# A change to a kernel

A Trainium2 kernel in raw Bass. Each change is traced through the code before it is run; then its result is given, and at the end why.

## The inputs

From the reference program:

~~~python
D_MODEL = 1024
BATCH = 1
SEQ = 256
DEPTH = 2
DEC_BATCH = 8
DEC_SEQ = 8
PAST_LEN = 2048
PAGE_SIZE = 128
HEAD_DIM = 64
ROPE_THETA = 10000.0
NORM_EPS = 1e-6
A_GROUPS = ((128, 1), (512, 4), (2048, 16))
A_HEADS_PER_GROUP = 4
A_HEADS = A_HEADS_PER_GROUP * 3
A_WIDTH = A_HEADS * HEAD_DIM
A_OUT = A_HEADS_PER_GROUP * HEAD_DIM
B_WIDTH = D_MODEL // 2
CONV_W = 3
C_HEADS = 8
C_KV_HEADS = 2
C_WIDTH = C_HEADS * HEAD_DIM
IDX_HEADS = 8
IDX_DIM = 64
TOPK_MAX = 256
Q_BLOCK = 128
D_FF = 2 * D_MODEL
IN_SPLITS = (A_WIDTH, A_WIDTH, A_WIDTH, B_WIDTH, B_WIDTH, B_WIDTH, C_WIDTH,
             C_KV_HEADS * HEAD_DIM, C_KV_HEADS * HEAD_DIM, IDX_HEADS * IDX_DIM, IDX_DIM, IDX_HEADS)
D_IN = 3 * A_WIDTH + 3 * B_WIDTH + C_WIDTH + 2 * C_KV_HEADS * HEAD_DIM + IDX_HEADS * IDX_DIM + IDX_DIM + IDX_HEADS
kernel_name = "hybrid_dilated_conv_dsa_macaron_step"
~~~

The reference program's inputs, by name, type and shape:

~~~text
x_prompt: float32 [1, 256, 1024]
x_sample: float32 [8, 8, 1024]
cache_c_kv: float32 [2, 160, 128, 2, 2, 64]
cache_c_idx: float32 [2, 160, 128, 64]
cache_a_kv0: float32 [2, 8, 128, 2, 4, 64]
cache_a_kv1: float32 [2, 8, 512, 2, 4, 64]
cache_a_kv2: float32 [2, 8, 2048, 2, 4, 64]
state_conv: float32 [2, 8, 2, 512]
page_table: int32 [8, 16]
ffn1_norm: float32 [2, 1024]
ffn1_wg: float32 [2, 1024, 2048]
ffn1_wu: float32 [2, 1024, 2048]
ffn1_wd: float32 [2, 2048, 1024]
mix_norm: float32 [2, 1024]
w_in: float32 [2, 1024, 5192]
q_norm_a: float32 [2, 64]
k_norm_a: float32 [2, 64]
q_norm_c: float32 [2, 64]
k_norm_c: float32 [2, 64]
conv_w: float32 [2, 3, 512]
w_branch_a: float32 [2, 256, 1024]
w_branch_b: float32 [2, 512, 1024]
w_branch_c: float32 [2, 512, 1024]
w_gate: float32 [2, 1024, 3072]
w_out: float32 [2, 1024, 1024]
ffn2_norm: float32 [2, 1024]
ffn2_wg: float32 [2, 1024, 2048]
ffn2_wu: float32 [2, 1024, 2048]
ffn2_wd: float32 [2, 2048, 1024]
~~~

## The kernel

This version passes the check below. Parts that the changes do not touch are left out, as marked.

~~~python
from contextlib import ExitStack
import concourse.bass as bass
from concourse import mybir
F32 = mybir.dt.float32
BF16 = mybir.dt.bfloat16
I32 = mybir.dt.int32
ALU = mybir.AluOpType
ACT = mybir.ActivationFunctionType
AX = mybir.AxisListType
P = 128
DEPTH = 2
D = 1024
KD = D // P
FF = 2048
KF = FF // P
NPROMPT, NB, NT = 256, 8, 8
NSAMP = NB * NT
T = NPROMPT + NSAMP
TILES = ((0, 128), (128, 128), (256, NSAMP))
HD = 64
SCALE = HD ** -0.5
EPS = 1e-6
PAST, PAGE, NPAGES, NPOOL = 2048, 128, 16, 160
TOPK_PROMPT, TOPK_SAMPLE = 64, 256
# ... lines 25 to 29 left out
A_TILES = 13
B_W = 512
QA, KA, VA, BU, BB, BC, QC, KC, QI, KI = 0, 768, 1536, 2304, 2816, 3328, 3840, 4352, 4608, 5120
TOKEN_UNITS = (("qi", 0), ("qi", 1), ("ki", 0), ("kc", 0), ("qc", 0), ("qc", 1),
               ("ka", 0), ("ka", 1), ("ka", 2), ("va", 0), ("va", 1), ("va", 2),
               ("qa", 0), ("qa", 1), ("qa", 2))
TURNED = [n for n, u in enumerate(TOKEN_UNITS) if u[0] != "va"]
IDX_UNITS = 3
# ... lines 38 to 46 left out
    at = 0
# ... lines 48 to 53 left out
NCB = _columns(CB, ("ident", 128), ("hide", 128), ("dilated", 2 * 3 * 256), ("cached", A_TILES * P),
               ("window", 3 * 120), ("rows", NB * 64))
PROMPT_JOBS = ([("a", j, hp, m) for j in range(2) for hp in range(2) for m in range(2)]
# ... lines 57 to 62 stand in the diff
        self.sem, self.per_layer, self.prime = sem, per_layer, prime
    def at(self, l, n):
        return l * self.per_layer + (n + self.prime)
class Steps:
    def __init__(self, eng, count, l):
        self.eng, self.count, self.n = eng, count, 0
        self.base = l * count.per_layer
# ... lines 70 to 75 left out
        self.base = self.base + i * each
    def end(self, times):
        assert self.n - self.start == self.each, ("steps in the loop", self.n - self.start)
        self.base = self.outer
        self.n = self.start + self.each * times
def unit_order(q):
    return sum(1 for x in range(q + 1) if x % SLOTS == q % SLOTS and x not in PADS)
SLOT_UNITS = [sum(1 for x in range(LAYER) if x % SLOTS == s and x not in PADS) for s in range(SLOTS)]
def trunk_step(nc, a, out):
    ctx = ExitStack()
    with ctx:
        def sb(name, cols, dt=F32, rows=P):
            return ctx.enter_context(nc.sbuf_tensor(name, [rows, cols], dt))
        def count(name, per_layer, prime=0):
# ... lines 90 to 103 stand in the diff
        y = sb("y", 3 * 256)
        uh = sb("uh", 4 * 258)
        us = sb("us", 4 * NB * 10)
# ... lines 107 to 114 stand in the diff
        aT = sb("aT", 2 * T)
        cT = sb("cT", 4 * T)
        cf = sb("cf", NCF)
        cb = sb("cb", NCB, BF16)
        ones = sb("ones", P)
# ... lines 120 to 125 stand in the diff
        wcol = sb("wcol", 4)
# ... lines 127 to 132 left out
        pages = sb("pages", P, I32, 1)
        ps = ctx.enter_context(nc.psum_tensor("ps", [P, 8 * 512], F32))
# ... lines 135 to 139 left out
            return cb[0:rows, at:at + n]
# ... lines 141 to 146 stand in the diff
        workP = kT[:, 1024:1536]
        scoreP = kT[:, 1536:2048]
# ... lines 149 to 155 stand in the diff
        branch = kbuf[:, 0:KD * T].rearrange("p (k t) -> p k t", k=KD)
        term = [pT[:, 0:T], pT[:, T:2 * T]]
# ... lines 158 to 167 left out
        vc3 = vc[:, :].rearrange("p (m c) -> p m c", m=3)
        z3, zt3, y3 = (v[:, :].rearrange("p (m c) -> p m c", m=3) for v in (z, zt, y))
        uh3 = uh[:, :].rearrange("p (c t) -> p c t", c=4)
        us4 = us[:, :].rearrange("p (c b t) -> p c b t", c=4, b=NB)
# ... lines 172 to 174 left out
        dil4 = cbf("dilated").rearrange("p (m g k) -> p m g k", m=2, g=3)
# ... lines 176 to 182 stand in the diff
        x_in = count("x_in", 0)
# ... lines 184 to 199 stand in the diff
        down_ready = count("down_ready", 3 * KD)
# ... lines 201 to 209 left out
        v_out = count("v_out", 16 * 8)
# ... lines 211 to 231 left out
        chosenP = count("chosenP", 1)
        chosenS = count("chosenS", 1)
        pj_scores = count("pj_scores", NPJ)
        pj_max = count("pj_max", NPJ)
        pj_exp = count("pj_exp", NPJ)
        pj_probs = count("pj_probs", NPJ)
        pj_turned = count("pj_turned", NPJ)
        pj_pT = count("pj_pT", NPJ)
        pj_out = count("pj_out", NPJ)
        pj_done = count("pj_done", NPJ)
        ak_in = count("ak_in", 16 * 3 * NB)
        av_in = count("av_in", 16 * 3 * NB)
        c_in = [count(f"c_in{e}", 16 * NPAGES * NB // 2) for e in range(2)]
        sj_q = count("sj_q", SAMPLE_JOBS)
        sj_kturned = count("sj_kturned", 4 * SAMPLE_JOBS, 1)
        sj_kT = count("sj_kT", 4 * SAMPLE_JOBS)
        sj_scores = count("sj_scores", 5 * SAMPLE_JOBS)
# ... lines 249 to 254 left out
        sj_out = count("sj_out", SAMPLE_JOBS, 1)
# ... lines 256 to 266 left out
        def alone(eng):
            eng.sem_inc(stood_alone.sem, 1)
        def load_index_pages(eng, l, e, i):
            dst = kip[e].rearrange("p (n b d) -> p n b d", n=NPAGES, b=2)
            for b2 in range(2):
                for n in range(NPAGES):
                    pg = eng.value_load(pages[0:1, bass.ds(i * 64 + (2 * e + b2) * NPAGES + n, 1)],
# ... lines 274 to 287 stand in the diff
            return r[:, 0:2 * per * n].rearrange("p (k n) -> p k n", n=n)[:, per * i:per * i + per, :]
        @block.sync
        def _(sp):
            for c in primed:
                sp.sem_inc(c.sem, c.prime)
            sp.dma_start(cf[:, :], a["const_f32"]).then_inc(consts_in.sem, 16)
            sp.dma_start(cb[:, :], a["const_bf16"]).then_inc(consts_in.sem, 16)
            sp.dma_start(xrows[:, 0:2, :], a["x_prompt"].rearrange("o (m p) c -> p (o m) c", p=P)).then_inc(x_in.sem, 16)
# ... lines 296 to 298 left out
            with sp.Fori(0, DEPTH) as l:
# ... lines 300 to 378 left out
                sp.wait_ge(ip_ready.sem, ip_ready.at(l, 16))
                alone(sp)
                load_a(0, 0, kbuf3, ak_in)
                with sp.Fori(0, NB - 1) as b:
                    sp.wait_ge(sj_kturned.sem, sj_kturned.at(l, 4) + b * 4)
                    alone(sp)
# ... lines 385 to 393 stand in the diff
            for m, (t0, rows) in enumerate(TILES):
                sp.wait_ge(y_rows.sem, m + 1)
                dst = out["y_prompt"][0, t0:t0 + P, :] if m < 2 else out["y_sample"].rearrange("b t c -> (b t) c")
                sp.dma_start(dst, yrows[0:rows, m, :]).then_inc(y_out.sem, 16)
            sp.wait_ge(y_out.sem, 16 * 3)
        @block.gpsimd
        def _(pool):
            pool.wait_ge(consts_in.sem, 48)
            with pool.Fori(0, DEPTH) as l:
# ... lines 403 to 414 left out
                for e in range(2):
# ... lines 416 to 422 stand in the diff
            mm, tr = nc.tensor.matmul, nc.tensor.transpose
# ... lines 424 to 435 stand in the diff
                    while q + n in PADS:
# ... lines 437 to 441 left out
                    pe.wait_ge(s.sem, s.at(l, 32 * unit_order(q)) + i * 64)
# ... lines 443 to 461 stand in the diff
                                pe.wait_ge(hid_ready.sem, hid_ready.at(l, f * KF + 2 * v + e - 1) + 8 * i)
                                for u in range(2):
# ... lines 464 to 470 stand in the diff
                                        used(q)
                    pe.wait_ge(hid_ready.sem, hid_ready.at(l, (f + 1) * KF))
                    project_out(2 * f, q0 + 16, KF, P, hid3)
                def project_out(n, q0, k, width, rhs):
                    per = width // P
                    for c in range(KD):
# ... lines 477 to 479 left out
                        if c >= 2:
                            pe.wait_ge(x_ready.sem, x_ready.at(l, n * KD + c - 1))
                        last = block_of(4 + c % 2, tiles(q, k, width), rhs, k, (c % per) * P)
# ... lines 483 to 488 stand in the diff
                    cols = 72 if kind == "ki" else 256
                    w = tiles(q, KD, cols)
                    arrived(q)
                    if n >= 2:
                        pe.wait_ge(z_ready.sem, z_ready.at(l, n - 1))
# ... lines 494 to 499 stand in the diff
                def turn(s):
                    kind, i = TOKEN_UNITS[TURNED[s]]
                    pe.wait_ge(y_ready.sem, y_ready.at(l, s + 1))
                    if s >= 1:
                        pe.wait_ge(t_ready.sem, t_ready.at(l, s))
                    for j in range(1 if kind in ("ki", "kc") else 2):
                        for m, (t0, rows) in enumerate(TILES):
                            last = tr(bank(4 + j, rows, at=t0), y3[0:rows, m, j * P:(j + 1) * P], ident[0:rows, 0:rows])
                    last.then_inc(y_turned.sem, 1)
# ... lines 509 to 545 left out
                def index_prompt():
                    for i in range(16):
# ... lines 548 to 550 left out
                        lo = (hh % 2) * 64
                        mm(bank(4 + i % 4, 256), qiT[lo:lo + 64, hh // 2, m * P:(m + 1) * P], kiT[lo:lo + 64, 0:256],
                           start=True, stop=True).then_inc(ip_ready.sem, 1)
                def conv_units():
                    pe.wait_ge(z_ready.sem, z_ready.at(l, len(TOKEN_UNITS)))
                    for c in range(12):
# ... lines 557 to 562 stand in the diff
                            pe.wait_ge(b_taken.sem, b_taken.at(l, c - 7))
                        last = block_of(c % 4, tiles(q, KD, 256), h3, KD, (c % 2) * P)
                        last.then_inc(b_ready.sem, 1)
                        if c % 2:
                            used(q)
                    pe.wait_ge(tail_ready.sem, tail_ready.at(l, 1))
                    for c in range(4):
                        last = tr(bank(6, P, 18, at=c * P), tail[:, c * 18:(c + 1) * 18], ident)
                    last.then_inc(tail_turned.sem, 1)
                def prompt_scores(n):
# ... lines 573 to 578 stand in the diff
                        q, k = ((qaT3[lo:lo + 64, 2 * g + j, m * P:(m + 1) * P], kaT3[lo:lo + 64, 2 * g + j, 0:nk])
                                if kind == "a" else (qcT3[lo:lo + 64, j, m * P:(m + 1) * P], kcT[lo:lo + 64, 0:nk]))
                        dst = bank(b, nk, at=g * 256)
                        mm(dst, q, k, start=True, stop=False)
                        if kind == "a":
                            last = mm(dst, cbf("ident"), dil4[:, m, g, 0:nk], start=False, stop=True)
# ... lines 585 to 599 stand in the diff
                    lo = e * 64
                    for i in range(parts * nt):
# ... lines 602 to 615 stand in the diff
                            pe.wait_ge(c_in[e].sem, c_in[e].at(l, 256 - e * 128) + b * 128)
                            alone(pe)
                        def keys_turn(c):
                            if kind == "a":
                                t0, n_, g = A_CHUNKS[c]
                                for j in range(2):
                                    for n in range(n_):
# ... lines 623 to 629 stand in the diff
                            if c == 0:
# ... lines 631 to 659 left out
                        scores(1)
# ... lines 661 to 668 stand in the diff
                            last = tr(ps[:, 2048 + n * rows:2048 + (n + 1) * rows], probs[lo:lo + rows, n * P:(n + 1) * P],
                                      ident[lo:lo + rows, lo:lo + rows])
                        last.then_inc(sj_turned.sem, 1)
                        pe.wait_ge(sj_pT.sem, sj_pT.at(l, j0 + 1) + b)
                        pe.wait_ge(sj_done.sem, sj_done.at(l, j0) + b)
                        if kind == "a":
                            pe.wait_ge(av_in.sem, av_in.at(l, 48) + b * 48)
                            for j in range(2):
                                for n in range(nt):
                                    v = (vbuf3[:, n, j * P:(j + 1) * P] if n < A_TILES
                                         else va3[:, 2, (n - A_TILES) * 256 + j * P:(n - A_TILES) * 256 + (j + 1) * P])
                                    last = mm(bank(3, 16, at=j * 16), v, pT[:, n * 32 + j * 16:n * 32 + (j + 1) * 16],
# ... lines 681 to 698 stand in the diff
                    for src, k, width, units in ((aT3, 2, 1024, 1), (None, KD, 256, 4), (bT3, 4, 512, 2), (None, KD, 256, 4),
# ... lines 700 to 711 left out
                    pe.wait_ge(m_added.sem, m_added.at(l, 24))
# ... lines 713 to 724 stand in the diff
                        turn(n - 1)
# ... lines 726 to 730 left out
                for n in range(IDX_UNITS, len(TOKEN_UNITS)):
                    token_unit(n)
# ... lines 733 to 750 stand in the diff
                pe.wait_ge(chosenS.sem, chosenS.at(l, 1))
# ... lines 752 to 757 left out
            pe.wait_ge(x_ready.sem, x_ready.at(DEPTH - 1, 3 * KD))
# ... lines 759 to 765 left out
        def _(act):
# ... lines 767 to 781 stand in the diff
                        for e in range(2):
# ... lines 783 to 788 stand in the diff
                    s = sum(1 for t in TURNED if t < n)
# ... lines 790 to 792 left out
                    two = bank(b).rearrange("p (m c) -> p m c", m=2)[:, :, 0:cols]
                    if kind == "va":
                        copy(va3[:, 0:2, i * 256:(i + 1) * 256], two)
                        copy(va3[0:NSAMP, 2, i * 256:(i + 1) * 256], rest).then_inc(z_ready.sem, 1)
# ... lines 797 to 840 left out
                def turn(s):
                    kind, i = TOKEN_UNITS[TURNED[s]]
                    act.wait_ge(y_turned.sem, y_turned.at(l, s + 1))
                    dst = {"qi": lambda j: qiT[:, 2 * i + j, :], "ki": lambda j: kiT, "kc": lambda j: kcT[:, :],
                           "qc": lambda j: qcT3[:, 2 * i + j, :], "ka": lambda j: kaT3[:, 2 * i + j, :],
                           "qa": lambda j: qaT3[:, 2 * i + j, :]}[kind]
                    for j in range(1 if kind in ("ki", "kc") else 2):
                        last = copy(dst(j), bank(4 + j, T))
                    last.then_inc(t_ready.sem, 1)
                    if kind == "ki":
                        act.dma_start(out["p_c_idx"][bass.ds(l, 1), 0].rearrange("o (m p) d -> p (o m) d", p=P),
                                      y3[:, 0:2, 0:HD]).then_inc(k_out.sem, 16)
                        act.dma_start(out["s_c_idx"][bass.ds(l, 1)].rearrange("o b t d -> (o b t) d"),
                                      y3[0:NSAMP, 2, 0:HD]).then_inc(k_out.sem, 16)
                    if kind == "kc":
                        act.dma_start(out["p_c_kv"][bass.ds(l, 1), 0, :, 0].rearrange("o (m p) g d -> p (o m) (g d)", p=P),
                                      y3[:, 0:2, 0:P]).then_inc(k_out.sem, 16)
                        act.dma_start(out["s_c_kv"][bass.ds(l, 1), :, :, 0].rearrange("o b t g d -> (o b t) (g d)"),
                                      y3[0:NSAMP, 2, 0:P]).then_inc(k_out.sem, 16)
                    if kind == "ka":
                        out_rows(i, 0, y3, 0, k_out)
                def pair(i, e):
                    def keys(c):
                        act.wait_ge(ki_turned.sem, ki_turned.at(l, 4 * e + c + 1) + 8 * i)
                        copy(kT[:, (c % 2) * 512:(c % 2) * 512 + 512], bank(4 + c % 2)).then_inc(ki_ready.sem, 1)
                    def rectify(c):
                        n = 512 if c < 4 else NSAMP
                        act.wait_ge(is_ready.sem, is_ready.at(l, 5 * e + c + 1) + 10 * i)
                        fn(relu[c % 2][:, 0:n], bank(6 + c % 2, n), ACT.Relu, scale=SCALE).then_inc(relu_ready.sem, 1)
                    for c in range(6):
                        if c < 4:
                            keys(c)
# ... lines 873 to 880 stand in the diff
                    token_unit(n)
# ... lines 882 to 907 left out
                def prompt_exp(n):
# ... lines 909 to 912 left out
                    fn(probs[:, base:base + parts * nk].rearrange("p (g k) -> p g k", g=parts),
                       ps[:, b * 512:b * 512 + parts * 256].rearrange("p (g k) -> p g k", g=parts)[:, :, 0:nk], ACT.Exp,
                       bias=small[:, n % 2:n % 2 + 1], scale=SCALE, accum_out=small[:, 2 + n % 2:3 + n % 2]).then_inc(pj_exp.sem, 1)
                prompt_exp(0)
                for n in range(NPJ):
                    kind, j, e, m = PROMPT_JOBS[n]
                    if n + 1 < NPJ:
# ... lines 920 to 926 stand in the diff
                    def keys(b):
# ... lines 928 to 935 left out
                    def one(b, e, more=True):
                        lo = e * 64
                        act.wait_ge(sj_max.sem, sj_max.at(l, j0 + 1) + b)
                        fn(probs[lo:lo + rows, 0:w], probs[lo:lo + rows, 0:w], ACT.Exp, bias=small[lo:lo + rows, 0:1], scale=SCALE,
                           accum_out=small[lo:lo + rows, 2:3]).then_inc(sj_exp.sem, 1)
                        if more:
                            keys(b + 1)
                        act.wait_ge(sj_turned.sem, sj_turned.at(l, j0 + 1) + b)
                        copy(pT[:, 0:wt], ps[:, 2048:2048 + wt]).then_inc(sj_pT.sem, 1)
# ... lines 945 to 953 left out
                for part in range(6):
                    for c in range(KD):
                        act.wait_ge(m_ready.sem, m_ready.at(l, at + 1))
                        if part % 2 == 0:
# ... lines 958 to 960 left out
                            copy(dst, bank(at % 4, T)).then_inc(m_taken.sem, 1)
                        else:
                            if gate >= 2:
                                act.wait_ge(m_added.sem, m_added.at(l, gate - 1))
                            if gate == 0:
                                act.wait_ge(tail_out.sem, tail_out.at(l, tail_out.per_layer))
                            ins = fn(silu[:, (gate % 2) * T:(gate % 2 + 1) * T], bank(at % 4, T), ACT.Sigmoid)
# ... lines 968 to 973 stand in the diff
                act.wait_ge(tail_out.sem, tail_out.at(l, tail_out.per_layer))
            for m, (t0, rows) in enumerate(TILES):
                act.wait_ge(y_turned_out.sem, m + 1)
                copy(yrows[0:rows, m, :], ps[0:rows, 0:D]).then_inc(y_rows.sem, 1)
        @block.vector
# ... lines 979 to 985 stand in the diff
            dve.wait_ge(consts_in.sem, 48)
# ... lines 987 to 1001 stand in the diff
                        for e in range(2):
                            dve.wait_ge(silu_ready.sem, silu_ready.at(l, f * KF + e + 1) + 2 * i)
# ... lines 1004 to 1136 left out
                def prompt_norm(n):
                    kind, j, e, m = PROMPT_JOBS[n]
                    w = (3 if kind == "a" else 1) * (m + 1) * P
                    base = (n % 2) * 768
                    dve.wait_ge(pj_exp.sem, pj_exp.at(l, n + 1))
                    step(nc.vector.reciprocal(small[:, 6 + n % 2:7 + n % 2], small[:, 2 + n % 2:3 + n % 2]))
                    ts(probs[:, base:base + w], probs[:, base:base + w], small[:, 6 + n % 2:7 + n % 2], None, ALU.mult
                       ).then_inc(pj_probs.sem, 1)
                def prompt_out(n):
# ... lines 1146 to 1153 stand in the diff
                        tok = NPROMPT + b * NT
                        for hp in range(2):
                            lo = hp * 64
                            if kind == "a":
                                for j in range(2):
                                    dst = qA[lo:lo + 64, e * 192:(e + 1) * 192].rearrange(
# ... lines 1160 to 1198 left out
                    def one(b, e, more=True, more_queries=True):
                        lo = e * 64
                        tok = NPROMPT + b * NT
                        dve.wait_ge(sj_exp.sem, sj_exp.at(l, j0 + 1) + b)
                        step(nc.vector.reciprocal(small[lo:lo + rows, 6:7], small[lo:lo + rows, 2:3]))
                        ts(probs[lo:lo + rows, 0:w], probs[lo:lo + rows, 0:w], small[lo:lo + rows, 6:7], None, ALU.mult
                           ).then_inc(sj_probs.sem, 1)
                        if more:
# ... lines 1207 to 1213 stand in the diff
                            p0 = hp * 64
                            if kind == "a":
                                dst = aT3[p0:p0 + 64, :, bass.ds(tok, NT)]
                                src = ps[p0:p0 + 64, 3 * 512:3 * 512 + 32].rearrange("p (j h t) -> p j h t", j=2, h=2)[:, :, hp, :]
                            else:
                                dst = cT3[p0:p0 + 64, :, bass.ds(tok, NT)]
                                src = ps[p0:p0 + 64, 3 * 512 + hp * 32:3 * 512 + hp * 32 + 32].rearrange("p (r t) -> p r t", r=4)
                            last = cp(dst, src)
                        last.then_inc(sj_done.sem, 1)
# ... lines 1223 to 1225 left out
                    with dve.Fori(0, NB // 2 - 1) as i:
                        step.loop(i, 4 + 4 * rounds_each)
# ... lines 1228 to 1233 stand in the diff
                norm(1)
# ... lines 1235 to 1240 left out
                for i in range(16):
                    m, hh = i // 8, i % 8
                    dve.wait_ge(rp_ready.sem, rp_ready.at(l, i + 1))
                    stt(scoreP3[:, m, :], relu_p[i % 4], wi[:, m * 8 + hh:m * 8 + hh + 1],
                        causal3[:, m, :] if hh == 0 else scoreP3[:, m, :], ALU.mult, ALU.add).then_inc(rp_added.sem, 1)
# ... lines 1246 to 1252 stand in the diff
                prompt_max(0)
                for n in range(NPJ):
                    if n + 1 < NPJ:
                        prompt_max(n + 1)
# ... lines 1257 to 1267 stand in the diff
                        dve.wait_ge(m_taken.sem, m_taken.at(l, part * 16 + KD + c + 1))
                        g = silu[:, (c % 2) * T:(c % 2 + 1) * T]
                        if part == 0:
                            tt(merged[:, c, :], merged[:, c, :], g, ALU.mult).then_inc(m_added.sem, 1)
                        else:
                            step(tt(term[c % 2], branch[:, c, :], g, ALU.mult))
                            tt(merged[:, c, :], merged[:, c, :], term[c % 2], ALU.add).then_inc(m_added.sem, 1)
# ... lines 1275 to 1293 left out
        at, n = table[name]
# ... lines 1295 to 1303 left out
    seq, at = tok // NT, tok % NT
# ... lines 1305 to 1358 left out
~~~

## The check

Each version is built for the chip and then run in the instruction-level simulator with its race detector on. The run must end, and the outputs must be finite and agree with the reference within bounds. A version can fail by a data race, a semaphore race, a deadlock, NaN or inf, wrong values, a read of memory that it has not written, or a refusal by the build. The simulator fills memory that was never written with NaN and refuses most reads of bytes that still belong to an earlier tile.

## Change 1, to the kernel above

~~~diff
--- before.py
+++ after.py
@@ -57,6 +57,8 @@
                + [("c", r, g, m) for r in range(4) for g in range(2) for m in range(2)])
 NPJ = len(PROMPT_JOBS)
 SAMPLE_JOBS = 2 * NB
+TOPK_ROUNDS = (9, 11, 2)
+assert TOPK_ROUNDS[0] + TOPK_ROUNDS[1] + (NB - 2) * TOPK_ROUNDS[2] == TOPK_SAMPLE // 8
 A_CHUNKS = ((0, 1, 0), (1, 4, 1), (5, 4, 2), (9, 4, 2))
 class Count:
     def __init__(self, sem, per_layer, prime=0):
@@ -90,14 +92,10 @@
             return Count(ctx.enter_context(nc.semaphore(name)), per_layer, prime)
         x = sb("x", KD * T)
         h = sb("h", KD * T)
-        hid = sb("hid", KF * T)
         ring = sb("ring", SLOTS * 2048)
         silu = sb("silu", 2 * T)
-        qaT = sb("qaT", 6 * T)
-        kaT = sb("kaT", 6 * T)
         qcT = sb("qcT", 4 * T)
         kcT = sb("kcT", T)
-        va = sb("va", 3 * 768)
         vc = sb("vc", 3 * 128)
         z = sb("z", 3 * 256)
         zt = sb("zt", 3 * 256)
@@ -107,8 +105,9 @@
         bT = sb("bT", 4 * T)
         outP = sb("outP", 512, BF16)
         outS = sb("outS", KEYS, BF16, 64)
-        kv = sb("kv", 2 * A_TILES * 256)
-        kbuf, vbuf = kv[:, 0:A_TILES * 256], kv[:, A_TILES * 256:]
+        wide = [KF * T, A_TILES * 256, A_TILES * 256, 6 * T, 6 * T, 3 * 768]
+        area = sb("area", sum(wide))
+        hid, kbuf, vbuf, qaT, kaT, va = (area[:, sum(wide[:i]):sum(wide[:i + 1])] for i in range(6))
         kT = sb("kT", 2048)
         probs = sb("probs", 2176)
         pT = sb("pT", 17 * 64)
@@ -120,6 +119,7 @@
         rot = sb("rot", 2 * 192)
         gains = sb("gains", 4 * P)
         vec = sb("vec", 36)
+        eps = sb("eps", 1)
         rs = sb("rs", T)
         hs = sb("hs", 4 * 12)
         wi = sb("wi", 24)
@@ -141,6 +141,9 @@
         def bank(i, n=512, rows=P, at=0):
             return ps[0:rows, i * 512 + at:i * 512 + at + n]
         ident = cst("ident")
+        pjT = [pT[:, 0:768], kT[:, 0:768]]
+        def pj_dst(lo, n):
+            return ps[lo:lo + 64, (n % 2) * 1024 + 768:(n % 2) * 1024 + 768 + P]
         srows = pT[:, 0:B_W]
         vrows = pT[:, B_W:B_W + P]
         trow = silu[:, 0:B_W]
@@ -149,7 +152,7 @@
         x3 = x[:, :].rearrange("p (k t) -> p k t", k=KD)
         h3 = h[:, :].rearrange("p (k t) -> p k t", k=KD)
         hid3 = hid[:, :].rearrange("p (k t) -> p k t", k=KF)
-        squares = hid[:, 0:KD * T]
+        squares = [(kT if k < 4 else probs)[:, (k % 4) * T:(k % 4 + 1) * T] for k in range(KD)]
         scoreS = hid[0:64, 0:KEYS]
         workS = hid[0:64, KEYS:2 * KEYS]
         merged = hid[:, 0:KD * T].rearrange("p (k t) -> p k t", k=KD)
@@ -176,7 +179,6 @@
         aT3 = aT[:, :].rearrange("p (j t) -> p j t", j=2)
         cT3 = cT[:, :].rearrange("p (r t) -> p r t", r=4)
         kbuf3, vbuf3 = (v[:, :].rearrange("p (n c) -> p n c", c=256) for v in (kbuf, vbuf))
-        cpages = [v[:, 0:NPAGES * 256].rearrange("p (n c) -> p n c", c=256) for v in (hid, kv)]
         xrows = hid[:, 0:3 * D].rearrange("p (m c) -> p m c", m=3)
         yrows = vbuf[:, 0:3 * D].rearrange("p (m c) -> p m c", m=3)
         consts_in = count("consts_in", 0)
@@ -184,16 +186,15 @@
         set_up = count("set_up", 0)
         turned_in = count("turned_in", 0)
         x_ready = count("x_ready", 3 * KD, KD)
+        sq_ready = count("sq_ready", 3 * KD, KD)
+        ms_ready = count("ms_ready", 3, 1)
         slot_in = [count(f"slot_in{s}", 32 * SLOT_UNITS[s]) for s in range(SLOTS)]
         unit_used = count("unit_used", LAYER, SLOTS)
         rows_in = count("rows_in", 16 * 17)
         vec_turned = count("vec_turned", 1)
         vec_ready = count("vec_ready", 1)
-        sq_ready = count("sq_ready", 3)
-        ms_ready = count("ms_ready", 3)
-        rec_ready = count("rec_ready", 3)
-        rs_ready = count("rs_ready", 3)
-        h_ready = count("h_ready", 3)
+        rms_ready = count("rms_ready", 3)
+        h_ready = count("h_ready", 3 * KD)
         gu_ready = count("gu_ready", 2 * KF)
         silu_ready = count("silu_ready", 2 * KF)
         hid_ready = count("hid_ready", 2 * KF, 2)
@@ -274,14 +275,17 @@
                                         min_val=0, max_val=NPOOL - 1)
                     eng.dma_start(dst[:, n, b2, :], a["cache_c_idx"][bass.ds(l, 1), bass.ds(pg, 1), :, :].rearrange(
                         "o q k d -> k (o q d)")).then_inc(kip_in[e].sem, 16)
-        def load_c_pages(eng, l, e):
-            with eng.Fori(0, NB // 2) as i:
-                eng.wait_ge(sj_out.sem, sj_out.at(l, NB + e - 1) + 2 * i)
-                alone(eng)
-                for n in range(NPAGES):
-                    pg = eng.value_load(pages[0:1, bass.ds(i * 32 + e * NPAGES + n, 1)], min_val=0, max_val=NPOOL - 1)
-                    eng.dma_start(cpages[e][:, n, :], a["cache_c_kv"][bass.ds(l, 1), bass.ds(pg, 1)].rearrange(
-                        "o q k s g d -> k (o q s g d)")).then_inc(c_in[e].sem, 16)
+        def cpage(i, e, n, c0, c1):
+            at = (e * NPAGES + n) * 256 + c0
+            if isinstance(i, int):
+                at += (i % 2) * (2 * NPAGES * 256)
+                return area[:, at:at + c1 - c0]
+            return area[:, bass.ds((i % 2) * (2 * NPAGES * 256) + at, c1 - c0)]
+        def load_c_pages(eng, l, i, e):
+            for n in range(NPAGES):
+                pg = eng.value_load(pages[0:1, bass.ds(i * 32 + e * NPAGES + n, 1)], min_val=0, max_val=NPOOL - 1)
+                eng.dma_start(cpage(i, e, n, 0, 256), a["cache_c_kv"][bass.ds(l, 1), bass.ds(pg, 1)].rearrange(
+                    "o q k s g d -> k (o q s g d)")).then_inc(c_in[e].sem, 16)
         block = ctx.enter_context(nc.Block())
         def dst_of(slot, n, i, per=4):
             r = ring[:, slot * 2048:(slot + 1) * 2048]
@@ -385,9 +389,11 @@
                     load_a(b + 1, 0, kbuf3, ak_in)
                     load_a_values(b)
                 load_a_values(NB - 1)
-                sp.wait_ge(chosenS.sem, chosenS.at(l, 1))
-                alone(sp)
-                load_c_pages(sp, l, 0)
+                with sp.Fori(1, NB // 2) as i:
+                    sp.wait_ge(sj_out.sem, sj_out.at(l, NB))
+                    sp.wait_ge(sj_out.sem, sj_out.at(l, NB - 3) + 2 * i)
+                    alone(sp)
+                    load_c_pages(sp, l, i, 0)
                 for n in range(SLOTS, len(post)):
                     load(POST + n, post[n])
                 load_ffn(FFN2, a["ffn2_wg"], a["ffn2_wu"], a["ffn2_wd"])
@@ -416,7 +422,14 @@
                     pool.wait_ge(ki_turned.sem, ki_turned.at(l, 4 * e + 4))
                     alone(pool)
                     load_index_pages(pool, l, e, 1)
-                load_c_pages(pool, l, 1)
+                pool.wait_ge(chosenS.sem, chosenS.at(l, 1))
+                alone(pool)
+                load_c_pages(pool, l, 0, 0)
+                with pool.Fori(0, NB // 2) as i:
+                    pool.wait_ge(sj_out.sem, sj_out.at(l, NB))
+                    pool.wait_ge(sj_out.sem, sj_out.at(l, NB - 2) + 2 * i)
+                    alone(pool)
+                    load_c_pages(pool, l, i, 1)
             pool.wait_ge(cache_moved.sem, cache_moved.per_layer * DEPTH)
         @block.tensor
         def _(pe):
@@ -424,12 +437,19 @@
             pe.wait_ge(consts_in.sem, 48)
             pe.wait_ge(x_in.sem, 32)
             pe.wait_ge(set_up.sem, 1)
+            def mean_square(l, n, k):
+                pe.wait_ge(sq_ready.sem, sq_ready.at(l, (n - 1) * KD + k + 1))
+                ins = mm(bank(6, T), ones[:, :], squares[k], start=(k == 0), stop=(k == KD - 1))
+                if k == KD - 1:
+                    ins.then_inc(ms_ready.sem, 1)
             for k in range(KD):
                 if k >= 2:
                     pe.wait_ge(x_ready.sem, k - 1)
                 for m, (t0, rows) in enumerate(TILES):
                     last = tr(bank(4 + k % 2, rows, at=t0), xrows[0:rows, m, k * P:(k + 1) * P], ident[0:rows, 0:rows])
                 last.then_inc(turned_in.sem, 1)
+            for k in range(KD):
+                mean_square(0, 0, k)
             with pe.Fori(0, DEPTH) as l:
                 def used(q):
                     n = 1
@@ -443,19 +463,13 @@
                 def tiles(q, k, n):
                     s = q % SLOTS
                     return ring[:, s * 2048:s * 2048 + k * n].rearrange("p (k n) -> p k n", n=n)
-                def mean_square(n):
-                    pe.wait_ge(sq_ready.sem, sq_ready.at(l, n + 1))
-                    for k in range(KD):
-                        last = mm(bank(4, T), ones[:, :], squares[:, k * T:(k + 1) * T], start=(k == 0), stop=(k == KD - 1))
-                    last.then_inc(ms_ready.sem, 1)
-                    pe.wait_ge(h_ready.sem, h_ready.at(l, n + 1))
-                    alone(pe)
-                def block_of(b, w, rhs, k, c0):
+                def block_of(b, w, rhs, k, c0, norm=None):
                     for j in range(k):
+                        if norm is not None:
+                            pe.wait_ge(h_ready.sem, h_ready.at(l, norm * KD + j + 1))
                         last = mm(bank(b, T), w[:, j, c0:c0 + P], rhs[:, j, :], start=(j == 0), stop=(j == k - 1))
                     return last
                 def ffn(f, q0):
-                    mean_square(2 * f)
                     with pe.Fori(0, 2) as i:
                         for v in range(4):
                             for e in range(2):
@@ -464,7 +478,8 @@
                                     q = q0 + 2 * v + u
                                     if e == 0:
                                         arrived(q, i)
-                                    last = block_of(2 * e + u, tiles(q, KD, 256), h3, KD, e * P)
+                                    last = block_of(2 * e + u, tiles(q, KD, 256), h3, KD, e * P,
+                                                    2 * f if v == e == u == 0 else None)
                                     if u == 1:
                                         last.then_inc(gu_ready.sem, 1)
                                     if e == 1:
@@ -483,6 +498,9 @@
                         last.then_inc(down_ready.sem, 1)
                         if c % per == per - 1:
                             used(q)
+                        if c >= 1:
+                            mean_square(l, n + 1, c - 1)
+                    mean_square(l, n + 1, KD - 1)
                 def token_unit(n):
                     kind, i = TOKEN_UNITS[n]
                     q = IN + n
@@ -494,6 +512,8 @@
                     for m, (t0, rows) in enumerate(TILES):
                         dst = bank(2 * (n % 2) + m // 2, cols, rows, at=(m % 2) * 256)
                         for k in range(KD):
+                            if n == 0 and m == 0:
+                                pe.wait_ge(h_ready.sem, h_ready.at(l, KD + k + 1))
                             last = mm(dst, h3[:, k, t0:t0 + rows], w[:, k, :], start=(k == 0), stop=(k == KD - 1))
                     last.then_inc(z_proj.sem, 1)
                     used(q)
@@ -557,6 +577,8 @@
                         q = B_UNITS + c // 2
                         if c % 2 == 0:
                             arrived(q)
+                        if c == 4:
+                            turn(len(TURNED) - 1)
                         if 4 <= c < 8:
                             pe.wait_ge(bu_copied.sem, bu_copied.at(l, c - 3))
                         if c >= 8:
@@ -573,6 +595,8 @@
                     kind, j, e, m = PROMPT_JOBS[n]
                     nk = (m + 1) * P
                     lo, b = e * 64, 2 * (n % 2)
+                    if n == next(i for i in range(NPJ) if PROMPT_JOBS[i][0] == "c"):
+                        pe.wait_ge(chosenP.sem, chosenP.at(l, 1))
                     if n >= 2:
                         pe.wait_ge(pj_exp.sem, pj_exp.at(l, n - 1))
                     for g in range(3 if kind == "a" else 1):
@@ -585,15 +609,17 @@
                         else:
                             last = mm(dst, cbf("hide"), outP3[:, m, 0:nk], start=False, stop=True)
                     last.then_inc(pj_scores.sem, 1)
-                def prompt_rest(n):
+                def prompt_turn(n):
+                    kind, j, e, m = PROMPT_JOBS[n]
+                    base = (n % 2) * 768
+                    pe.wait_ge(pj_probs.sem, pj_probs.at(l, n + 1))
+                    for i in range((3 if kind == "a" else 1) * (m + 1)):
+                        last = tr(bank(4 + 2 * (n % 2), P, at=i * P), probs[:, base + i * P:base + (i + 1) * P], ident)
+                    last.then_inc(pj_turned.sem, 1)
+                def prompt_values(n):
                     kind, j, e, m = PROMPT_JOBS[n]
                     nt = m + 1
                     parts = 3 if kind == "a" else 1
-                    base = (n % 2) * 768
-                    pe.wait_ge(pj_probs.sem, pj_probs.at(l, n + 1))
-                    for i in range(parts * nt):
-                        last = tr(bank(4, P, at=i * P), probs[:, base + i * P:base + (i + 1) * P], ident)
-                    last.then_inc(pj_turned.sem, 1)
                     pe.wait_ge(pj_pT.sem, pj_pT.at(l, n + 1))
                     if n >= 2:
                         pe.wait_ge(pj_done.sem, pj_done.at(l, n - 1))
@@ -602,14 +628,14 @@
                         g, kt = i // nt, i % nt
                         v = (va3[:, kt, g * 256 + (2 * j + e) * 64:g * 256 + (2 * j + e) * 64 + 64] if kind == "a"
                              else vc3[:, kt, e * 64:e * 64 + 64])
-                        last = mm(ps[lo:lo + 64, (6 + n % 2) * 512:(6 + n % 2) * 512 + P], v, pT[:, i * P:(i + 1) * P],
+                        last = mm(pj_dst(lo, n), v, pjT[n % 2][:, i * P:(i + 1) * P],
                                   start=(i == 0), stop=(i == parts * nt - 1))
                     last.then_inc(pj_out.sem, 1)
                 def sample_jobs(kind):
                     j0 = 0 if kind == "a" else NB
                     rows, nt = (32, 16) if kind == "a" else (64, 17)
-                    def scores_of(b, e):
-                        lo = e * 64
+                    def scores_of(i, e):
+                        b, lo = 2 * i + e, e * 64
                         if kind == "a":
                             pe.wait_ge(ak_in.sem, ak_in.at(l, 48) + b * 48)
                         else:
@@ -623,7 +649,7 @@
                                         last = tr(bank(4 + 2 * (c % 2) + j, P, at=n * P), kbuf3[:, t0 + n, j * P:(j + 1) * P], ident)
                             else:
                                 for n in range(4):
-                                    last = tr(bank(4 + 2 * (c % 2), P, at=n * P), cpages[e][:, 4 * c + n, 0:P], ident)
+                                    last = tr(bank(4 + 2 * (c % 2), P, at=n * P), cpage(i, e, 4 * c + n, 0, P), ident)
                             last.then_inc(sj_kturned.sem, 1)
                         def scores(c):
                             kt = kT[:, (c % 2) * 1024:(c % 2) * 1024 + 1024]
@@ -661,8 +687,8 @@
                         keys_turn(3)
                         for c in range(2, 5):
                             scores(c)
-                    def values_of(b, e):
-                        lo = e * 64
+                    def values_of(i, e):
+                        b, lo = 2 * i + e, e * 64
                         pe.wait_ge(sj_probs.sem, sj_probs.at(l, j0 + 1) + b)
                         alone(pe)
                         for n in range(nt):
@@ -681,18 +707,24 @@
                                               start=(n == 0), stop=(n == nt - 1))
                         else:
                             for n in range(nt):
-                                v = cpages[e][:, n, P:256] if n < NPAGES else vc3[:, 2, :]
+                                v = cpage(i, e, n, P, 256) if n < NPAGES else vc3[:, 2, :]
                                 last = mm(bank(3, 64), v, pT[:, n * 64:(n + 1) * 64], start=(n == 0), stop=(n == nt - 1))
                         last.then_inc(sj_out.sem, 1)
-                    def one(b, e):
-                        scores_of(b + 1, 1 - e)
-                        values_of(b, e)
+                    def two(i):
+                        scores_of(i, 1)
+                        values_of(i, 0)
+                        scores_of(i + 1, 0)
+                        values_of(i, 1)
                     scores_of(0, 0)
-                    with pe.Fori(0, NB // 2 - 1) as i:
-                        one(2 * i, 0)
-                        one(2 * i + 1, 1)
-                    one(NB - 2, 0)
-                    values_of(NB - 1, 1)
+                    if kind == "a":
+                        with pe.Fori(0, NB // 2 - 1) as i:
+                            two(i)
+                    else:
+                        for i in range(NB // 2 - 1):
+                            two(i)
+                    scores_of(NB // 2 - 1, 1)
+                    values_of(NB // 2 - 1, 0)
+                    values_of(NB // 2 - 1, 1)
                 def merge():
                     at = 0
                     q = POST
@@ -713,12 +745,11 @@
                     project_out(1, q, KD, 256, merged)
                 pe.wait_ge(rows_in.sem, rows_in.at(l, rows_in.per_layer))
                 alone(pe)
-                tr(bank(6, 36), vrows[0:36, :], ident[0:36, 0:36])
+                tr(bank(7, 36), vrows[0:36, :], ident[0:36, 0:36])
                 for c in range(4):
-                    last = tr(bank(6, 16, at=64 + 16 * c), srows[0:16, c * P:(c + 1) * P], ident[0:16, 0:16])
+                    last = tr(bank(7, 16, at=64 + 16 * c), srows[0:16, c * P:(c + 1) * P], ident[0:16, 0:16])
                 last.then_inc(vec_turned.sem, 1)
                 ffn(0, FFN1)
-                mean_square(1)
                 for n in range(IDX_UNITS):
                     token_unit(n)
                     if n:
@@ -733,18 +764,19 @@
                     while s < len(TURNED) and TURNED[s] < n:
                         turn(s)
                         s += 1
-                turn(s)
+                conv_units()
                 pe.wait_ge(t_ready.sem, t_ready.at(l, len(TURNED)))
-                conv_units()
                 pe.wait_ge(b_taken.sem, b_taken.at(l, 8))
                 pe.wait_ge(tail_rows.sem, tail_rows.at(l, 1))
                 prompt_scores(0)
+                prompt_scores(1)
+                prompt_turn(0)
                 for n in range(NPJ):
+                    if n + 2 < NPJ:
+                        prompt_scores(n + 2)
                     if n + 1 < NPJ:
-                        if PROMPT_JOBS[n + 1][0] == "c" and PROMPT_JOBS[n][0] == "a":
-                            pe.wait_ge(chosenP.sem, chosenP.at(l, 1))
-                        prompt_scores(n + 1)
-                    prompt_rest(n)
+                        prompt_turn(n + 1)
+                    prompt_values(n)
                 pe.wait_ge(pj_done.sem, pj_done.at(l, NPJ))
                 alone(pe)
                 sample_jobs("a")
@@ -767,15 +799,19 @@
             fn = nc.scalar.activation
             def copy(dst, src):
                 return fn(dst, src, ACT.Copy)
+            def squares_of_x(l, n):
+                for k in range(KD):
+                    act.wait_ge(x_ready.sem, x_ready.at(l, (n - 1) * KD + k + 1))
+                    fn(squares[k], x3[:, k, :], ACT.Square).then_inc(sq_ready.sem, 1)
             for k in range(KD):
                 act.wait_ge(turned_in.sem, k + 1)
                 copy(x3[:, k, :], bank(4 + k % 2, T)).then_inc(x_ready.sem, 1)
+            act.wait_ge(set_up.sem, 1)
+            squares_of_x(0, 0)
             with act.Fori(0, DEPTH) as l:
                 def norm(n):
-                    act.wait_ge(x_ready.sem, x_ready.at(l, n * KD))
-                    fn(squares, x[:, :], ACT.Square).then_inc(sq_ready.sem, 1)
-                    act.wait_ge(rec_ready.sem, rec_ready.at(l, n + 1))
-                    fn(rs[:, :], rs[:, :], ACT.Sqrt).then_inc(rs_ready.sem, 1)
+                    act.wait_ge(ms_ready.sem, ms_ready.at(l, n))
+                    fn(rs[:, :], bank(6, T), ACT.Sqrt, bias=eps[:, :]).then_inc(rms_ready.sem, 1)
                 def ffn(f):
                     norm(2 * f)
                     with act.Fori(0, KF // 2) as i:
@@ -783,6 +819,7 @@
                             act.wait_ge(gu_ready.sem, gu_ready.at(l, f * KF + e + 1) + 2 * i)
                             act.wait_ge(hid_ready.sem, hid_ready.at(l, f * KF + e - 1) + 2 * i)
                             fn(silu[:, e * T:(e + 1) * T], bank(2 * e, T), ACT.Silu).then_inc(silu_ready.sem, 1)
+                    squares_of_x(l, 2 * f + 1)
                 def token_unit(n):
                     kind, i = TOKEN_UNITS[n]
                     cols = 72 if kind == "ki" else 256
@@ -873,8 +910,8 @@
                         if c >= 1:
                             rectify(c - 1)
                 ev = act.wait_ge(vec_turned.sem, vec_turned.at(l, 1))
-                copy(vec[:, :], bank(6, 36))
-                copy(us4[:, :, :, 0:2], bank(6, 64, at=64).rearrange("p (c b j) -> p c b j", c=4, b=NB)).then_inc(vec_ready.sem, 1)
+                copy(vec[:, :], bank(7, 36))
+                copy(us4[:, :, :, 0:2], bank(7, 64, at=64).rearrange("p (c b j) -> p c b j", c=4, b=NB)).then_inc(vec_ready.sem, 1)
                 ffn(0)
                 norm(1)
                 for n in range(IDX_UNITS):
@@ -920,7 +957,8 @@
                         prompt_exp(n + 1)
                     w = (3 if kind == "a" else 1) * (m + 1) * P
                     act.wait_ge(pj_turned.sem, pj_turned.at(l, n + 1))
-                    copy(pT[:, 0:w], ps[:, 4 * 512:4 * 512 + w]).then_inc(pj_pT.sem, 1)
+                    at = (4 + 2 * (n % 2)) * 512
+                    copy(pjT[n % 2][:, 0:w], ps[:, at:at + w]).then_inc(pj_pT.sem, 1)
                 def sample_jobs(kind):
                     j0 = 0 if kind == "a" else NB
                     rows, w, wt = (32, 2048, 512) if kind == "a" else (64, 2176, 17 * 64)
@@ -968,6 +1006,7 @@
                             ins.then_inc(m_taken.sem, 1)
                             gate += 1
                         at += 1
+                squares_of_x(l, 2)
                 ffn(1)
                 act.wait_ge(k_out.sem, k_out.at(l, k_out.per_layer))
                 act.wait_ge(v_out.sem, v_out.at(l, v_out.per_layer))
@@ -979,7 +1018,7 @@
         def _(dve):
             tt, ts, stt, red = nc.vector.tensor_tensor, nc.vector.tensor_scalar, nc.vector.scalar_tensor_tensor, nc.vector.tensor_reduce
             cp = nc.vector.tensor_copy
-            setup = [nc.vector.memset(ones[:, :], 1.0 / D)]
+            setup = [nc.vector.memset(ones[:, :], 1.0 / D), nc.vector.memset(eps[:, :], EPS)]
             for t in (z, zt, y, va, vc, qA, qC, uh):
                 setup.append(nc.vector.memset(t[:, :], 0.0))
             setup[-1].then_inc(set_up.sem, 1)
@@ -987,15 +1026,13 @@
             with dve.Fori(0, DEPTH) as l:
                 step = Steps(dve, steps, l)
                 def norm(n):
-                    dve.wait_ge(ms_ready.sem, ms_ready.at(l, n + 1))
-                    step(ts(rs[:, :], bank(4, T), EPS, None, ALU.add))
-                    nc.vector.reciprocal(rs[:, :], rs[:, :]).then_inc(rec_ready.sem, 1)
                     if n == 0:
                         dve.wait_ge(vec_ready.sem, vec_ready.at(l, 1))
-                    dve.wait_ge(rs_ready.sem, rs_ready.at(l, n + 1))
+                    dve.wait_ge(rms_ready.sem, rms_ready.at(l, n + 1))
+                    step(nc.vector.reciprocal(rs[:, :], rs[:, :]))
                     for k in range(KD):
-                        last = stt(h3[:, k, :], x3[:, k, :], vec[:, n * KD + k:n * KD + k + 1], rs[:, :], ALU.mult, ALU.mult)
-                    last.then_inc(h_ready.sem, 1)
+                        stt(h3[:, k, :], x3[:, k, :], vec[:, n * KD + k:n * KD + k + 1], rs[:, :], ALU.mult, ALU.mult
+                            ).then_inc(h_ready.sem, 1)
                 def ffn(f):
                     norm(2 * f)
                     with dve.Fori(0, KF // 2) as i:
@@ -1146,8 +1183,7 @@
                     kind, j, e, m = PROMPT_JOBS[n]
                     dst = (aT3 if kind == "a" else cT3)[e * 64:e * 64 + 64, j, m * P:(m + 1) * P]
                     dve.wait_ge(pj_out.sem, pj_out.at(l, n + 1))
-                    b = (6 + n % 2) * 512
-                    cp(dst, ps[e * 64:e * 64 + 64, b:b + P]).then_inc(pj_done.sem, 1)
+                    cp(dst, pj_dst(e * 64, n)).then_inc(pj_done.sem, 1)
                 def sample_jobs(kind, rounds_each):
                     j0, rows, w = (0, 32, 2048) if kind == "a" else (NB, 64, 2176)
                     def queries(b, e):
@@ -1207,7 +1243,7 @@
                             scores(b + 1, 1 - e)
                         if more_queries:
                             queries(b + 2, e)
-                        for r in range(rounds_each):
+                        for r in range(rounds_each if more_queries else 0):
                             topk_round()
                         dve.wait_ge(sj_out.sem, sj_out.at(l, j0 + 1) + b)
                         for hp in range(2):
@@ -1228,6 +1264,8 @@
                         one(2 * i, 0)
                         one(2 * i + 1, 1)
                     step.end(NB // 2 - 1)
+                    if rounds_each:
+                        tt(outS[:, :], workS, scoreS, ALU.is_equal).then_inc(chosenS.sem, 1)
                     one(NB - 2, 0, True, False)
                     one(NB - 1, 1, False, False)
                 ffn(0)
@@ -1246,7 +1284,7 @@
                     dve.wait_ge(rp_added.sem, rp_added.at(l, i + 1))
                 for s in range(IDX_UNITS, len(TURNED)):
                     turned_unit(s)
-                    if s < IDX_UNITS + 8:
+                    if s < IDX_UNITS + TOPK_ROUNDS[0]:
                         topk_round(scoreS if s == IDX_UNITS else workS)
                 topk_prompt()
                 conv()
@@ -1257,11 +1295,10 @@
                     prompt_norm(n)
                     if n:
                         prompt_out(n - 1)
-                    if n % 3 == 0:
+                    if n % 2 == 0 and n < 2 * TOPK_ROUNDS[1]:
                         topk_round()
                 prompt_out(NPJ - 1)
-                sample_jobs("a", 2)
-                tt(outS[:, :], workS, scoreS, ALU.is_equal).then_inc(chosenS.sem, 1)
+                sample_jobs("a", TOPK_ROUNDS[2])
                 sample_jobs("c", 0)
                 for part in range(3):
                     for c in range(KD):
~~~

### Trace

1. Hunks in order.
- Constants: `TOPK_ROUNDS = (9, 11, 2)`.
- Buffers: `hid, kbuf, vbuf, qaT, kaT, va` become slices of one `area`; `eps` is added.
- Views: `pjT`, `pj_dst`; `squares` moves from `hid` to `kT`/`probs`; `cpages` goes.
- Counts: `sq_ready` and `h_ready` per k, `ms_ready` primed by 1, `rms_ready` replaces two.
- `cpage`/`load_c_pages`: double-buffered pages in `area`, semaphores `c_in[e]`, `sj_out`.
- sync and gpsimd: sync loads (i>=1, e=0); gpsimd loads (0,0) and every e=1.
- tensor: mean square to bank 6, `conv_units` holds the last `turn`, the prompt pipeline is one job deeper, c jobs are unrolled, vec turn goes to bank 7.
- scalar: `squares_of_x`, Sqrt with bias, `pjT` copies.
- vector: `norm`, `pj_dst`, top-k rounds, earlier `chosenS`.

2. Rounds. Turned units s = 3..11 give 9. Prompt jobs with n even and n < 22 (n = 0..20) give 11; `NPJ` is 24. In the a sample jobs the loop has six jobs with `more_queries`, so 12. Total 32 = 256/8, and `chosenS` follows the sixth loop job. The sum closes.

3. Space and map. `wide` is 5120, 3328, 3328, 1920, 1920, 2304, total 17920 words, equal to the old separate tensors. Only `eps` adds 4 bytes. `hid` is 0:5120, `kbuf` to 8448, `vbuf` to 11776, `qaT` to 13696, `kaT` to 15616, `va` to 17920. Pages occupy 0:8192 (i even) and 8192:16384 (i odd), within bounds. `va3[:, 2]` starts at 17152, so no page touches it.

4. Do pages overwrite live data? (0,0) writes 0:4096, over `scoreS` and most of `workS`; it waits `chosenS`, incremented by the `is_equal` that reads both. (0,1) writes 4096:8192, over `kbuf`; it waits `sj_out.at(l, NB)`, after every a job. Odd pages cover the end of `kbuf`, `vbuf`, `qaT`, `kaT` and the first row block of `va`, with the same wait. Reuse: (2,0) waits `NB - 3 + 4 = NB + 1`, c job 0 done; (2,1) waits `NB + 2`, c job 1 done. The bytes are protected.

5. Norm chain. Start: `sq_ready.at(0, -KD + k + 1)` is k+1, matching ACT's eight increments. `ms_ready.at(l, 0)` is 3l+1, met by the initial pass and then by `mean_square(l, 3, ...)` of the previous layer. Bank 6 keeps the mean until ACT reads it; the vec turn now uses bank 7. ACT's bias reads `eps` after `set_up`, whose increment is on a later memset of the same vector queue. Each `h_ready` value n*KD + k + 1 has one producer in order. This chain holds.

6. Squares. They take columns 0:1280 of `kT` and `probs`, clear of `scoreP`; `workP` starts at 1024, so the overlap is 1024:1280. The n=1 squares are consumed before `ms_ready`, and `scoreP`/`workP` work follows `norm(1)`. For n=2 the sample jobs are over. `pjT[1]` ends at 768, below `workP`. No live clash appears.

7. Last turn inside `conv_units`: PE runs c = 0..3 in banks 0..3, then turns into banks 4 and 5 before waiting `bu_copied`. If ACT handles its last turn before the copies, PE reaches that turn without waiting for them, so no cycle shows.

8. Prompt PSUM. `pj_dst` is column 768 of a two-bank pair: bank 1 or 3, bytes beside score group g=2. PE order at trip n is scores(n+2), turn(n+1), values(n). DVE `prompt_max(n+2)` precedes `prompt_norm(n+1)`, whose `pj_probs` turn(n+1) awaits, so DVE's score reads are ordered. ACT's `prompt_exp(n+2)` is issued after the copy for job n, and of ACT values(n) waits only that copy. For n = 0, exp(2) reads banks 0 and 1 while values(0) writes bank 1, columns 256:384. The bytes are disjoint, but the Trainium skill's PSUM page says engines must be kept apart by bank and quadrant, and no printed wait does so. Lines 909 to 912, with waits of `prompt_exp`, are left out; a wait there on `pj_out` could order the pair. Whether the check counts disjoint columns as a conflict is not settled here. This stays a possible fault.

9. Semaphore `c_in[0]`. Each load adds 16 DMAs × 16 = 256. The consumer waits `c_in[e].at(l, 256 - e * 128) + b * 128`: for b=0 it is 256 in layer 0, for b=2 it is 512. Is the first 256 only from (0,0)? gpsimd issues (0,0) after `chosenS`. sync issues (1,0) after `sj_out.at(l, NB)` and `sj_out.at(l, NB - 1)`, both met by the last a job's values. At that moment PE has not passed its wait for 256, since `sample_jobs("c")` comes after, and neither queue waits for (0,0) to land. So pages of (1,0) from the sync queue and (0,0) from the gpsimd queue can be in flight together, both adding to `c_in[0]`. Before the change, the second load waited `sj_out.at(l, NB - 1) + 2`, i.e. c job 0 finished, which implied the first 256 had been seen. That wait has gone.

10. Semaphore `c_in[1]`, gpsimd. i=0 waits NB and NB-2; i=1 waits NB and NB. Nothing separates them, so 32 DMAs share one count, while PE's wait for b=1 is `128 + 128 = 256`. The Trainium skill's DMA page says that with two DMAs in flight on one semaphore the later one's early completions can fill the count, and asks for one semaphore per in-flight slot. One queue does not help, since completion is not FIFO.

11. A correction of scope: the later pair also overlaps. (2,0) waits `NB + 1`, when c job 0 is done, while (1,0) may still be landing; PE's 512 for b=2 can take increments of (2,0). The ambiguity thus repeats.

12. Could some printed line close it? `alone(sp)` only increments `stood_alone` on its own engine. The page buffers alternate, but `c_in` has one entry per e and none per i parity. The wait of 256 can be met by different increments.

13. Weighing. Space, rounds, norms and page overwrites close. Step 8 is met earlier but concerns disjoint bytes and a left-out wait. Steps 9 and 10 are plain from the printed waits and do not depend on timing: the second load is unordered with PE's wait on the first. The forecast is a semaphore race on `c_in`, with a PSUM bank conflict as the next likeliest failure.

Verdict before the run: it fails with a semaphore race (chance of passing: 20 in 100).

### Result

The version failed with a data race.

~~~text
PsumBankConflict: PSUM bank conflict (core 0): PE WRITE(ps) and the earlier Activation READ(ps) both use PSUM bank 1, partitions 0-31, and nothing orders them: the earlier instruction is Activation instruction #214 and engine PE is only synchronized with Activation instructions through #213.
Prior Instruction I-9277 : ACT Activation wait:S[pj_max]>=R[Activation_tmp_9274] out=[dt.float32@probs_set:[[2176, 128], [1, 384]], dt.float32@small_set+2:[[8, 128], [1, 1]]] in=[dt.float32@ps_set:[[4096, 128], [256, 3], [1, 128]], dt.float32@small_set:[[8, 128], [1, 1]], 0.125, 0] func=ActivationFunctionType.Exp  update:S[pj_exp]++1
Current Instruction I-6061 :  PE Matmult wait:S[pj_pT]>=R[PE_tmp_6038] out=[dt.float32@ps_set+768:[[4096, 64], [1, 128]]] in=[dt.float32@pT_set:[[1088, 128], [1, 128]], dt.float32@area_set+15616:[[17920, 128], [1, 64]]] start_tensor_calc=True stop_tensor_calc=False tile_size=(128, 64) tile_position=(0, 0) 
~~~

## Trying a fix

Step 8: PE's write at `ps` 768 is `prompt_values(0)`; Activation #214 is `prompt_exp(2)`, while `pj_pT` orders only #213. Values need banks 5 and 7, free after that copy. Steps 9 to 11 need loads ordered after `c_in` waits; `va` reuse likewise needs `v_out`.

~~~diff
--- before.py
+++ after.py
@@ -144,5 +144,5 @@
         pjT = [pT[:, 0:768], kT[:, 0:768]]
         def pj_dst(lo, n):
-            return ps[lo:lo + 64, (n % 2) * 1024 + 768:(n % 2) * 1024 + 768 + P]
+            return ps[lo:lo + 64, (n % 2) * 1024 + 2816:(n % 2) * 1024 + 2816 + P]
         srows = pT[:, 0:B_W]
         vrows = pT[:, B_W:B_W + P]
@@ -393,4 +393,5 @@
                     sp.wait_ge(sj_out.sem, sj_out.at(l, NB))
                     sp.wait_ge(sj_out.sem, sj_out.at(l, NB - 3) + 2 * i)
+                    sp.wait_ge(sj_kturned.sem, sj_kturned.at(l, 4 * NB - 7) + 8 * i)
                     alone(sp)
                     load_c_pages(sp, l, i, 0)
@@ -429,4 +430,6 @@
                     pool.wait_ge(sj_out.sem, sj_out.at(l, NB))
                     pool.wait_ge(sj_out.sem, sj_out.at(l, NB - 2) + 2 * i)
+                    pool.wait_ge(sj_kturned.sem, sj_kturned.at(l, 4 * NB - 3) + 8 * i)
+                    pool.wait_ge(v_out.sem, v_out.at(l, v_out.per_layer))
                     alone(pool)
                     load_c_pages(pool, l, i, 1)
~~~

Values(n) now follows the copy from its bank, and turn(n+2) waits, through `pj_probs`, for DVE's read of it. The `sj_kturned` waits place each page load after PE's wait for the preceding load of that e, without a cycle. `v_out` protects the `va` rows under page (1,1), if all eight of its transfers are issued before the c jobs, which is likely. Left-out waits and further hidden overlaps of `area` remain the risk. Chance of passing: 72 in 100.

The patched version stopped with an error in the simulator.

~~~text
RuntimeError: Attempt to update semaphore #165 c_in0 but it's being used by a software dma
~~~

### A second try, on top of the first

The simulator no longer reports the bank conflict. It stops on ownership of `c_in0`, so the first patch fell short: it ordered the increments but left two kinds of DMA on one semaphore. gpsimd issues `load_c_pages(pool, l, 0, 0)`, a software DMA into `c_in[0]`, and sync then issues pages (1,0) to (3,0) into the same count. Change 1 brought this about by moving only the first load to gpsimd. The early load should keep its queue, so it needs a count of its own, `c_first`, of 256 per layer. Then `c_in[0]` receives 3 × 256, and PE's waits become 256, 512 and 768 for b = 2, 4 and 6. For e = 1 the four loads and their waits stay as they are.

~~~diff
--- before.py
+++ after.py
@@ -243,5 +243,6 @@
         ak_in = count("ak_in", 16 * 3 * NB)
         av_in = count("av_in", 16 * 3 * NB)
-        c_in = [count(f"c_in{e}", 16 * NPAGES * NB // 2) for e in range(2)]
+        c_first = count("c_first", 16 * NPAGES)
+        c_in = [count(f"c_in{e}", 16 * NPAGES * (NB // 2 - 1 + e)) for e in range(2)]
         sj_q = count("sj_q", SAMPLE_JOBS)
         sj_kturned = count("sj_kturned", 4 * SAMPLE_JOBS, 1)
@@ -286,5 +287,5 @@
                 pg = eng.value_load(pages[0:1, bass.ds(i * 32 + e * NPAGES + n, 1)], min_val=0, max_val=NPOOL - 1)
                 eng.dma_start(cpage(i, e, n, 0, 256), a["cache_c_kv"][bass.ds(l, 1), bass.ds(pg, 1)].rearrange(
-                    "o q k s g d -> k (o q s g d)")).then_inc(c_in[e].sem, 16)
+                    "o q k s g d -> k (o q s g d)")).then_inc((c_first if isinstance(i, int) else c_in[e]).sem, 16)
         block = ctx.enter_context(nc.Block())
         def dst_of(slot, n, i, per=4):
@@ -643,5 +644,6 @@
                             pe.wait_ge(ak_in.sem, ak_in.at(l, 48) + b * 48)
                         else:
-                            pe.wait_ge(c_in[e].sem, c_in[e].at(l, 256 - e * 128) + b * 128)
+                            got = c_first if b == 0 else c_in[e]
+                            pe.wait_ge(got.sem, got.at(l, e * 128 if b else 256) + b * 128)
                             alone(pe)
                         def keys_turn(c):
~~~

Each page count now has one issuing queue: `c_first` and `c_in[1]` on gpsimd, `c_in[0]` on sync. The c jobs are unrolled, so b is a Python integer and the choice of count is made at build time. The earlier `sj_kturned` waits still separate successive loads. One semaphore is added, a small risk at number 165 of 256. Later sample jobs and the reuse of `area` may still hide a fault that no run has reached. Chance of passing: 77 in 100.

The patched version passed the check.

The bank conflict and the refusal of `c_in0` are cured; no chip run was made. The `c_in` race was not reported in any run, so its `sj_kturned` waits are not proven. Sync's first one is more order than `c_first` needs: page load (1,0) gives up its overlap with (0,0). Beginning that wait at i = 2 would keep it, since `c_first` already holds the increments of (0,0) apart. The `v_out` wait guesses at left-out stores and was not tested alone.

## Why change 1 failed

The deciding rule, from the Trainium skill's PSUM page, is that two engines need order on a shared bank and quadrant, even at disjoint columns. Before the change the outputs lay in banks 6 and 7, apart from the scores in banks 0 to 3.

The second rule comes from the simulator: a semaphore used by a software DMA takes no update from the sync queue's DMAs. Before, sync alone fed `c_in[0]`.

On a chip the bank fault is real where the two accesses overlap in time: the page measures errors and wrong data for such pairs.

The trace in hindsight. Step 8 found this pair, then shelved it: "Whether the check counts disjoint columns as a conflict is not settled here." The bank rule it had just cited does count them, and the message shows that the check does too. It also stopped at PE against ACT: with the output in bank 1, `prompt_out(0)` on DVE reads that bank with no printed order against `prompt_exp(2)` (not run). Step 13 called step 8 the earlier fault, yet ranked it second.

Steps 9 to 11 recount correctly, but that race was not reached by the failing version's run. Step 9 saw that both the sync and the gpsimd queue add to `c_in[0]` and treated it as a matter of order alone. The second run shows that order does not make that sharing legal, and the patched version gives the gpsimd load its own count.

Step 4's "The bytes are protected" was too broad. Odd pages cover the whole first row block of `va`, columns 15616 to 16384 of `area`, and the `sj_out` waits order PE's reads, not stores that may still read `va`. The code that issues those stores is left out, so a race there is likely but was not run. The patched version adds a `v_out` wait before the gpsimd loads, whose page (1,1) reaches those rows.

To carry over. When a change packs a matmul output into spare columns of a PSUM bank, list every other engine's access to that bank and quadrant, the next jobs' reads included, and require an ordering wait for each pair even where the columns are disjoint. When it moves a DMA to another queue, check also which queues then share its semaphore.
